# A change to a kernel

A Trainium2 kernel in raw Bass. Each change is traced through the code before it is run; then its result is given, and at the end why.

## The inputs

From the reference program:

~~~python
D_MODEL = 1024
BATCH = 1
SEQ = 256
DEPTH = 1
DEC_BATCH = 1
DEC_SEQ = 1024
PAST_LEN = 128
GRID_W = 64
RW_HEAD = 64
RW_HEADS = D_MODEL // RW_HEAD
RW_WIDTH = RW_HEADS * RW_HEAD
W_RANK = 64
A_RANK = 64
G_RANK = 128
DECAY_SCALE = math.exp(-0.5)
GN_EPS = 64e-5
ATT_HEAD = 128
ATT_Q_HEADS = D_MODEL // ATT_HEAD
ATT_KV_HEADS = 2
ATT_GROUP = ATT_Q_HEADS // ATT_KV_HEADS
ATT_Q = ATT_Q_HEADS * ATT_HEAD
ATT_KV = ATT_KV_HEADS * ATT_HEAD
Q_BLOCK = 128
ROPE_THETA = 10000.0
RMS_EPS = 1e-6
N_BRANCH = 2
D_FF = 4 * D_MODEL
LN_EPS = 1e-5
ALPHA = (2 * DEPTH) ** 0.25
BETA = (8 * DEPTH) ** -0.25
RW_SPLIT = [RW_WIDTH, RW_WIDTH, RW_WIDTH, 2 * W_RANK, 2 * A_RANK, G_RANK]
RW_COLS = sum(RW_SPLIT)
IN_SPLIT = [RW_COLS, ATT_Q, ATT_KV, ATT_KV, N_BRANCH * D_MODEL]
IN_COLS = sum(IN_SPLIT)
kernel_name = 'hybrid_rwkv7_axial_gqa_encoder'
_drawn_inputs = setup_inputs
def setup_inputs(seed: int = 0) -> dict:
    key = jax.random.key(seed)
    ks = iter(jax.random.split(key, 40))
    f32 = jnp.float32
    def nrm(shape, scale):
        return jax.random.normal(next(ks), shape, f32) * scale
    def unif(shape, lo, hi):
        return jax.random.uniform(next(ks), shape, f32, lo, hi)
    L, C, D = DEPTH, RW_WIDTH, D_MODEL
    return {
        'x_prompt': nrm((BATCH, SEQ, D), 1.0),
        'x_sample': nrm((DEC_BATCH, DEC_SEQ, D), 1.0),
        'w_in': nrm((L, D, IN_COLS), D ** -0.5),
        'rw_mu_prev': unif((L, RW_COLS), 0.0, 0.5),
        'rw_mu_next': unif((L, RW_COLS), 0.0, 0.5),
        'rw_w0': nrm((L, 2, C), 0.5) - 1.0,
        'rw_w_up': nrm((L, 2, W_RANK, C), 0.5 * W_RANK ** -0.5),
        'rw_a0': nrm((L, 2, C), 0.5),
        'rw_a_up': nrm((L, 2, A_RANK, C), 0.5 * A_RANK ** -0.5),
        'rw_g_up': nrm((L, G_RANK, C), G_RANK ** -0.5),
        'rw_k_k': 0.85 + nrm((L, C), 0.1),
        'rw_k_a': 1.0 + nrm((L, C), 0.1),
        'rw_r_k': nrm((L, C), 0.1),
        'rw_gn_g': 1.0 + nrm((L, C), 0.1),
        'rw_gn_b': nrm((L, C), 0.01),
        'q_norm': 1.0 + nrm((L, ATT_HEAD), 0.1),
        'k_norm': 1.0 + nrm((L, ATT_HEAD), 0.1),
        'w_proj_rwkv': nrm((L, C, D), BETA * C ** -0.5),
        'w_proj_attn': nrm((L, ATT_Q, D), BETA * ATT_Q ** -0.5),
        'w_out': nrm((L, D, D), BETA * D ** -0.5),
        'ln1_g': 1.0 + nrm((L, D), 0.1),
        'ln1_b': nrm((L, D), 0.01),
        'w_ff1': nrm((L, D, D_FF), BETA * D ** -0.5),
        'w_ff2': nrm((L, D_FF, D), BETA * D_FF ** -0.5),
        'ln2_g': 1.0 + nrm((L, D), 0.1),
        'ln2_b': nrm((L, D), 0.01),
    }
def setup_inputs(seed=0):
    import zlib
    import numpy as np
    out = dict(_drawn_inputs(seed))
    spreads = {}
    factors = {'rw_w0': 2.805,
     'rw_w_up': 8.0,
     'rw_a0': 2.978,
     'rw_a_up': 4.452,
     'rw_k_k': 22.137,
     'rw_k_a': 4.955,
     'rw_gn_g': 6.171,
     'rw_gn_b': 64.0,
     'q_norm': 8.0,
     'k_norm': 8.0,
     'w_proj_attn': 3.366,
     'ln1_b': 5.453,
     'ln2_b': 5.646}
    for name, (base, spread) in spreads.items():
        noise = np.random.default_rng([zlib.crc32(name.encode()), seed]).standard_normal(out[name].shape)
        drawn = base * np.exp(spread * noise) if base else spread * noise
        out[name] = __import__('jax').numpy.asarray(drawn.astype(out[name].dtype))
    for name, factor in factors.items():
        out[name] = (out[name] * factor).astype(out[name].dtype)
    return out
~~~

## The kernel

This version passes the check below. Parts that the changes do not touch are left out, as marked.

~~~python
import math
from contextlib import ExitStack
import concourse.bass as bass
from concourse import mybir
F32 = mybir.dt.float32
ALU = mybir.AluOpType
ACT = mybir.ActivationFunctionType
AX = mybir.AxisListType
D = 1024
KT = D // 128
SEQ_S, SEQ_P = 1024, 256
T = SEQ_S + SEQ_P
SPANS = [(0, 512), (512, 512), (1024, 256)]
PAIRS = 8
CH = 64
# ... lines 16 to 20 left out
QH, KVH, HD = 8, 2, 128
ATT_SCALE = HD ** -0.5
FFN = 8
B_R, B_K, B_V, B_LOW, B_Q, B_AK, B_AV, B_GATE = 0, 8, 16, 24, 27, 35, 37, 39
# ... lines 25 to 31 left out
NCONST = C_CEN + 64
(P_MP, P_MN, P_W0, P_A0, P_KK, P_KA, P_RK, P_GG, P_GB) = (0, 3, 6, 8, 10, 11, 12, 13, 14)
P_OM, P_OKA = 15, 18
NPAIR = 15
G_MP, G_MN, G_QK, G_L1G, G_L1B, G_L2G, G_L2B = 0, 3, 6, 16, 24, 32, 40
NGLOB = 48
G_OM = 48
def dense_block(pe, ps, bank, w, act):
    for j, (t0, n) in enumerate(SPANS):
        for k in range(KT):
            last = pe.matmul(ps[:, bank + j, 0:n], w[:, 128 * k:128 * k + 128], act[:, k, t0:t0 + n],
                             start=(k == 0), stop=(k == KT - 1))
    return last
# ... lines 45 to 50 left out
    for j, (t0, n) in enumerate(SPANS):
        last = pe.matmul(ps[:, bank + j, 0:n], lhsT, src[:, t0:t0 + n], start=True, stop=True)
    return last
class Chain:
    def __init__(self, eng, sem, base=0):
        self.eng, self.sem, self.base, self.n = eng, sem, base, 0
    def __call__(self, ins):
        self.n += 1
        ins.then_inc(self.sem, 1)
    def sync(self):
        self.eng.wait_ge(self.sem, self.base + self.n)
    def then(self, ins):
        self(ins)
        self.sync()
class Stage:
    def __init__(self, nc, tag):
        self.nc, self.tag, self.ctx, self.used = nc, tag, ExitStack(), []
    def __enter__(self):
        self.ctx.__enter__()
        return self
    def __exit__(self, *a):
        self.ctx.__exit__(*a)
        self.nc.clear_and_free_semaphores(self.used)
        self.nc.all_engine_barrier()
    def sb(self, name, *shape):
        return self.ctx.enter_context(self.nc.sbuf_tensor(f"{self.tag}_{name}", list(shape), F32))
    def psum(self):
        return self.ctx.enter_context(self.nc.psum_tensor(f"{self.tag}_ps", [128, 8, 512], F32))
    def sem(self, name):
        self.used.append(self.nc.alloc_semaphore(f"{self.tag}_{name}"))
        return self.used[-1]
    def sems(self, names):
        return [self.sem(n) for n in names.split()]
    def block(self):
        return self.ctx.enter_context(self.nc.Block())
def set_of(ps, bank):
    return ps[:, bank:bank + 3, :].rearrange("p b n -> p (b n)")[:, 0:T]
def load_stage(nc, hbm, xT, cst, glob):
    with Stage(nc, "ld") as st:
        loaded, = st.sems("loaded")
        om, = st.sems("om")
        block = st.block()
        @block.sync
        def _(sp):
            sp.dma_start(cst[:, :], hbm["consts"]).then_inc(loaded, 16)
            sp.dma_start(glob[:, 0:NGLOB], hbm["glob"]).then_inc(loaded, 16)
            sp.dma_start(xT[:, :, :], hbm["xT"].rearrange("(k p) t -> p k t", p=128)).then_inc(loaded, 16)
            sp.wait_ge(loaded, 48)
        @block.vector
        def _(dve):
            ch = Chain(dve, om)
            dve.wait_ge(loaded, 48)
            ch.then(dve.tensor_tensor(glob[:, G_OM:G_OM + 3], glob[:, G_MP:G_MP + 3], glob[:, G_MN:G_MN + 3], ALU.add))
            ch.then(dve.tensor_scalar(glob[:, G_OM:G_OM + 3], glob[:, G_OM:G_OM + 3], -1.0, 1.0, ALU.mult, ALU.add))
def attention_heads(nc, hbm, xT, cst, glob, qs, qp, ks, kp, vt):
    with Stage(nc, "qk") as st:
# ... lines 107 to 110 left out
        ps = st.psum()
        w_ready = st.sems("w_ready0 w_ready1")
        tab_ready, wv_ready = st.sems("tab_ready wv_ready")
        z_ready, sq_ready, zq_done, stat_ready, rt_ready, zn_ready, rot_ready, xc_ready = st.sems(
# ... lines 115 to 118 left out
        block = st.block()
        @block.sync
        def _(sp):
            for sem in (rot_used, rope_done):
                sp.sem_inc(sem, 1)
            def load(s, head):
                sp.dma_start(w[s][:, :], hbm["w_in"][B_Q + head:B_Q + head + 1, :, :].rearrange("a p n -> (a p) n")
                             if isinstance(head, int) else
                             hbm["w_in"][bass.ds(head + B_Q, 1), :, :].rearrange("a p n -> (a p) n")).then_inc(w_ready[s], 16)
            load(0, 0)
            load(1, 1)
            sp.dma_start(cos[:, :], hbm["cos"]).then_inc(tab_ready, 16)
            sp.dma_start(sin[:, :], hbm["sin"]).then_inc(tab_ready, 16)
            sp.dma_start(wv[:, :, :], hbm["w_in"][B_AV:B_AV + 2, :, :].rearrange("a p n -> p a n")).then_inc(wv_ready, 16)
            with sp.Fori(1, nh // 2, 1) as i:
                for s in range(2):
                    sp.wait_ge(z_ready, i * 2 + (s - 1))
                    load(s, i * 2 + s)
            sp.wait_ge(tab_ready, 32)
# ... lines 138 to 160 left out
        def _(act):
            with act.Fori(0, nh // 2, 1) as i:
                for s in range(2):
                    act.wait_ge(z_ready, i * 2 + s + 1)
                    act.activation(sq[s][:, :], set_of(ps, 3 * s), ACT.Square).then_inc(sq_ready, 1)
                for s in range(2):
                    act.wait_ge(stat_ready, i * 2 + s + 1)
                    act.activation(rt[s][:, :], set_of(ps, 3 * s), ACT.Ln, bias=cst[:, C_EPS:C_EPS + 1],
                                   scale=D / HD).then_inc(ln_done, 1)
                    act.wait_ge(ln_done, i * 2 + s + 1)
                    settle(act, passed)
                    act.activation(rt[s][:, :], rt[s][:, :], ACT.Exp, scale=-0.5).then_inc(rt_ready, 1)
            for t in range(T // 128):
                act.wait_ge(v_ready, t + 1)
                act.activation(vt[:, t, :], ps[:, 6 + t % 2, 0:256], ACT.Copy).then_inc(v_used, 1)
        @block.gpsimd
        def _(pool):
            pool.wait_ge(tab_ready, 32)
            with pool.Fori(0, nh // 2, 1) as i:
                for s in range(2):
                    pool.wait_ge(zn_ready, i * 2 + s + 1)
                    pool.wait_ge(rope_done, i * 4 + 1)
                    pool.tensor_tensor(xc[s][:, :], zq[s][:, :], cos[:, :], ALU.mult).then_inc(xc_ready, 1)
        @block.vector
        def _(dve):
            def heads(i, out_s, out_p, h0):
# ... lines 187 to 194 left out
                for s in range(2):
                    dve.wait_ge(rot_ready, n + s + 1)
                    dve.wait_ge(tab_ready, 32)
                    dve.tensor_tensor(tmp[s][:, :], set_of(ps, 3 * s), sin[:, :], ALU.mult).then_inc(rot_used, 1)
# ... lines 199 to 208 left out
def attention_core(nc, hbm, cst, qs, qp, ks, kp, vt):
    with Stage(nc, "at") as st:
# ... lines 211 to 213 left out
        mx, nm, rs, ri = (st.sb(n, 128, 2) for n in ("mx", "nm", "rs", "ri"))
        ps = st.psum()
        (q_staged, s_ready, nm_ready, exp_done, p_ready, t_ready, pT_dve, pT_act, o_ready, o_done, out_done,
         chain, ri_done) = st.sems("q_staged s_ready nm_ready exp_done p_ready t_ready pT_dve pT_act o_ready o_done out_done chain ri_done")
# ... lines 218 to 220 left out
        block = st.block()
# ... lines 222 to 231 left out
        def _(pool):
            pool.sem_inc(o_done, 2)
            pool.sem_inc(t_ready, 2)
            def stage(run, j, g, c):
                pool.wait_ge(s_ready, g + 1)
                pool.tensor_copy(qt[c][:, :], q_at(run, j)).then_inc(q_staged, 1)
            schedule(pool, stage)
        @block.tensor
        def _(pe):
# ... lines 241 to 257 left out
            def values(run, g, c):
                _, _, t0, kv, nk, _ = run
# ... lines 260 to 282 left out
        def _(act):
            act.sem_inc(exp_done, 1)
            def one(run, j, g, c):
                nk = run[4]
                act.wait_ge(nm_ready, g + 1)
                act.wait_ge(t_ready, g + 1)
                act.activation(p[c][:, 0:nk], ps[:, 2 * c:2 * c + 2, :].rearrange("p b n -> p (b n)")[:, 0:nk], ACT.Exp,
                               bias=nm[:, c:c + 1], scale=ATT_SCALE, accum_out=rs[:, c:c + 1]).then_inc(exp_done, 1)
                act.wait_ge(t_ready, g + 3)
                act.wait_ge(o_ready, g + 1)
                act.activation(pT[c][:, SEQ_S // 2:SEQ_S // 2 + nk // 2], ps[:, 5, 0:nk // 2], ACT.Copy).then_inc(pT_act, 1)
            schedule(act, one)
        @block.vector
        def _(dve):
            def probabilities(run, g, c):
                nk = run[4]
                dve.wait_ge(s_ready, g + 2)
                dve.reduce_max(mx[:, c:c + 1], ps[:, 2 * c:2 * c + 2, :].rearrange("p b n -> p (b n)")[:, 0:nk],
                               AX.X).then_inc(chain, 1)
                dve.wait_ge(chain, g + 1)
                dve.tensor_scalar(nm[:, c:c + 1], mx[:, c:c + 1], -ATT_SCALE, None, ALU.mult).then_inc(nm_ready, 1)
                dve.wait_ge(exp_done, g + 2)
                dve.reciprocal(ri[:, c:c + 1], rs[:, c:c + 1]).then_inc(ri_done, 1)
# ... lines 306 to 330 left out
        def _(sp):
            for sem in (s_ready, pT_dve, pT_act, o_ready):
                sp.sem_inc(sem, 1)
            tiles = sum(r[5] for r in runs)
            sp.wait_ge(o_done, tiles + 2)
            sp.dma_start(hbm["o_att"][:, :, 0:SEQ_S], qs[:, :].rearrange("p (h t) -> p h t", t=SEQ_S)).then_inc(out_done, 16)
            sp.dma_start(hbm["o_att"][:, :, SEQ_S:T], qp[:, :].rearrange("p (h t) -> p h t", t=SEQ_P)).then_inc(out_done, 16)
            sp.wait_ge(out_done, 32)
def shift_mix(dve, ch, out, src, mp, mn):
# ... lines 340 to 385 stand in the diff
        lw = [st.sb(f"lw{i}", 128, 256) for i in range(2)]
        pcs = st.sb("pcs", 128, PAIRS, NPAIR + 5)
        resets = st.sb("resets", 128, GT)
        k, r, v, kh, rs, tq, bon = (st.sb(n, 128, T) for n in ("k", "r", "v", "kh", "rs", "tq", "bon"))
        kt = [st.sb(f"kt{d}", 128, T) for d in range(2)]
        a = [[st.sb(f"a{i}{d}", 128, T) for d in range(2)] for i in range(2)]
        cw = [st.sb(f"cw{d}", 128, T) for d in range(2)]
# ... lines 393 to 395 left out
        ldst = st.sb("ldst", 128, T)
        ps = st.psum()
        KH, R = 2 * CH, 3 * CH
        bones = cst[:, C_BONES:C_BONES + 128]
        w_ready, lw_ready = st.sems("wk_ready wr_ready wv_ready"), st.sems("lw_ready0 lw_ready1")
        pc_ready, om_ready, set_up, pc_chain = st.sems("pc_ready om_ready set_up pc_chain")
        z_s, z_p = st.sems("k_s r_s v_s"), st.sems("k_p r_p v_p")
        own = st.sems("own_k own_r own_v")
        mix_s, mix_p = st.sems("mix_ks mix_rs mix_vs"), st.sems("mix_kp mix_rp mix_vp")
        low_ready, low_done, free6, free7 = st.sems("low_ready low_done free6 free7")
# ... lines 406 to 411 stand in the diff
        def used(bank, p, what):
            names = USES[bank]
            n = p * len(names) + names.index(what)
            return n if bank == 7 or (p == 0 and what in names[:4]) else n - 1
        def seg(x, j):
            t0, n = SPANS[j]
            return x[:, t0:t0 + n]
# ... lines 419 to 426 left out
        block = st.block()
        @block.sync
        def _(sp):
            blocks = (B_K, B_R, B_V)
            def weights(c, p):
                sp.dma_start(w[c][:, :], hbm["w_in"][blocks[c] + p]).then_inc(w_ready[c], 16)
            def low_weights(p):
                sp.dma_start(lw[p % 2][:, :], hbm["w_low"][p][:, 0:256]).then_inc(lw_ready[p % 2], 16)
            def send_half(p, d, hf):
# ... lines 436 to 448 stand in the diff
                    send_half(p - 1, 1, 0)
                    send_half(p - 1, 1, 1)
                if 0 < p < PAIRS - 1:
                    sp.wait_ge(low_ready, 6 * p)
                    low_weights(p + 1)
                if p < PAIRS - 1:
                    sp.wait_ge(z_p[0], p + 1)
                    weights(0, p + 1)
                if p:
                    sp.wait_ge(l0_copied, p)
                    sp.wait_ge(l1_copied, p)
                    sp.dma_start(hbm["ld"][p - 1], ldst[:, :]).then_inc(ld_sent, 16)
                    sp.wait_ge(bonus_done, p)
                    sp.dma_start(hbm["bon"][p - 1], bon[:, :]).then_inc(bon_sent, 16)
                if p < PAIRS - 1:
                    for c in (1, 2):
                        sp.wait_ge(z_p[c], p + 1)
                        weights(c, p + 1)
                if p < PAIRS:
                    sp.wait_ge(mix_s[2], p + 1)
# ... lines 469 to 474 stand in the diff
            for i in range(3):
# ... lines 476 to 481 stand in the diff
                    last = pe.matmul(ps[:, bank + j, 0:n], w[c][:, 128 * i:128 * i + 128], xT[:, i, t0:t0 + n],
                                     start=(i == 0), stop=(i == KT - 1))
                if j:
                    last.then_inc((z_s, z_p)[j - 1][c], 1)
            def low_piece(p, which, j):
# ... lines 487 to 492 stand in the diff
                last.then_inc(low_ready, 1)
            def lower(p, d, bank):
                for c in range(NCH):
                    n = slot_of(p, d, c // HC)
                    if c % HC == 0:
                        pe.wait_ge(ub_done, 6 * n + 6)
                    for h in range(2):
                        for half in range(2):
                            ak = ub[n % 3][64 * h:64 * h + 64, c % HC, CH * h + 32 * half:CH * h + 32 * half + 32]
                            kh_ = ub[n % 3][64 * h:64 * h + 64, c % HC, KH + 32 * half:KH + 32 * half + 32]
                            lhsT, rhs = (ak, kh_) if d == 0 else (kh_, ak)
                            at = 64 * h + 32 * half
                            last = pe.matmul(ps[at:at + 32, bank + c // 16, 32 * (c % 16):32 * (c % 16) + 32], lhsT, rhs,
                                             start=True, stop=True)
                    if c % HC == HC - 1:
                        last.then_inc(l_done, 1)
            def square_sums(p, bank, j):
# ... lines 510 to 517 stand in the diff
                low_piece(p, 0, 0)
                span(0, 0, 1)
                low_piece(p, 0, 1)
                if p:
                    pe.wait_ge(bonus_done, p)
                    lower(p - 1, 0, 3)
# ... lines 524 to 530 stand in the diff
                    pe.wait_ge(free6, used(6, p, "L"))
                    pe.wait_ge(free7, used(7, p, "a0"))
                    lower(p - 1, 1, 6)
# ... lines 534 to 537 left out
                pe.wait_ge(w_ready[2], 16 * p + 16)
                pe.wait_ge(mix_s[0], p + 1)
# ... lines 540 to 545 left out
                pe.wait_ge(mix_p[0], p + 1)
                span(2, 0, 2)
                square_sums(p, 6, 2)
                pe.wait_ge(mix_s[1], p + 1)
# ... lines 550 to 559 stand in the diff
            def sigmoids(p, which, j):
                n = SPANS[j][1]
                act.wait_ge(low_ready, 6 * p + 3 * which + j + 1)
                for d in range(2):
                    b = (P_W0, P_A0)[which] + d
                    act.activation(seg((cw, a[p % 2])[which][d], j), ps[:, 6 + d, 0:n], ACT.Sigmoid,
                                   bias=pcs[:, p, b:b + 1]).then_inc((free6, free7)[d], 1)
            def scale_own(p, c, x, part):
                s = pcs[:, p, P_OM + (1, 0, 2)[c]:P_OM + (1, 0, 2)[c] + 1]
                bank = (0, 3, 0)[c]
                act.wait_ge((z_s, z_p)[part][c], p + 1)
                if part == 0:
                    act.activation(x[:, 0:SEQ_S], ps[:, bank:bank + 2, :].rearrange("p b n -> p (b n)"), ACT.Copy,
                                   scale=s).then_inc(own[c], 1)
                else:
                    act.activation(x[:, SEQ_S:T], ps[:, bank + 2, 0:SEQ_P], ACT.Copy, scale=s).then_inc(own[c], 1)
            def logs(p, bank, j):
                act.wait_ge(ss_ready, 3 * p + j + 1)
                act.activation(seg(rs, j), ps[:, bank, 0:SPANS[j][1]], ACT.Ln).then_inc((free6, free7)[bank - 6], 1)
            def lower_out(p, d):
# ... lines 580 to 591 stand in the diff
                after(act, e_done, 4 * p)
                sigmoids(p, 0, 0)
                after(act, kh_done, p)
                scale_own(p, 0, k, 0)
                sigmoids(p, 0, 1)
                if p:
                    lower_out(p - 1, 0)
                scale_own(p, 0, k, 1)
                sigmoids(p, 0, 2)
                if p:
                    lower_out(p - 1, 1)
                act.wait_ge(mix_s[0], p + 1)
                act.wait_ge(mix_p[0], p + 1)
                act.activation(tq[:, :], k[:, :], ACT.Square, scale=pcs[:, p, P_KK:P_KK + 1]).then_inc(sq_done, 1)
# ... lines 606 to 612 left out
                after(act, bonus_done, p)
# ... lines 614 to 618 left out
                act.wait_ge(free6, used(6, p + 1, "w0"))
                act.wait_ge(free7, used(7, p + 1, "w0"))
                act.activation(rs[:, :], rs[:, :], ACT.Exp, scale=-0.5).then_inc(rs_done, 1)
                act.wait_ge(scan_done, 10 * p + 10)
                for d in range(2):
# ... lines 624 to 631 stand in the diff
                pool.memset(x[:, :, 0:1], 1.0).then_inc(set_up, 1)
            pool.memset(resets[:, :], 1.0).then_inc(pc_chain, 1)
            pool.wait_ge(pc_chain, 1)
            pool.memset(resets[:, :].rearrange("p (c n) -> p c n", n=CH)[:, :, 0:1], 0.0).then_inc(set_up, 1)
        @block.vector
        def _(dve):
            ch = Chain(dve, chain)
            dve.wait_ge(pc_ready, 16)
            om = pcs[:, :, P_OM:P_OM + 3]
            ch.then(dve.tensor_tensor(om, pcs[:, :, P_MP:P_MP + 3], pcs[:, :, P_MN:P_MN + 3], ALU.add))
            ch(dve.tensor_scalar(om, om, -1.0, 1.0, ALU.mult, ALU.add))
# ... lines 643 to 648 stand in the diff
                spans = ((0, SEQ_S, ps[:, bank:bank + 2, :].rearrange("p b n -> p (b n)")), (SEQ_S, T, ps[:, bank + 2, 0:SEQ_P]))
                for part in parts:
                    at, end, z = spans[part]
                    n = end - at
                    dve.wait_ge(own[c], 2 * p + part + 1)
                    ch(dve.scalar_tensor_tensor(x[:, at + 1:end], z[:, 0:n - 1], mp, x[:, at + 1:end], ALU.mult, ALU.add))
                ch.sync()
                for part in parts:
                    at, end, z = spans[part]
                    n = end - at
                    dve.scalar_tensor_tensor(x[:, at:end - 1], z[:, 1:n], mn, x[:, at:end - 1], ALU.mult, ALU.add).then_inc(
                        (mix_s, mix_p)[part][c], 1)
            def mixed(p, c):
                dve.wait_ge(mix_s[c], p + 1)
                dve.wait_ge(mix_p[c], p + 1)
# ... lines 664 to 687 left out
            for p in range(PAIRS):
# ... lines 689 to 693 left out
                dve.wait_ge(free6, used(6, p, "w2") + 1)
                dve.wait_ge(free7, used(7, p, "w2") + 1)
# ... lines 696 to 718 left out
                ch.then(dve.tensor_scalar(rs[:, :], rs[:, :], 1e12, pcs[:, p, P_KK:P_KK + 1], ALU.min, ALU.mult))
                dve.tensor_tensor(kh[:, :], rs[:, :], k[:, :], ALU.mult).then_inc(kh_done, 1)
                mixed(p, 2)
                dve.wait_ge(bonus_ready, p + 1)
                dve.tensor_tensor(bon[:, :], set_of(ps, 3), v[:, :], ALU.mult).then_inc(bonus_done, 1)
                dve.wait_ge(kh_done, p + 1)
            products(PAIRS - 1, 0)
            products(PAIRS - 1, 1)
# ... lines 727 to 733 stand in the diff
        ld = [st.sb(f"ld{i}", 128, 120, 32) for i in range(2)]
        inv = [st.sb(f"inv{i}", 128, 32, 4, 32) for i in range(2)]
        flip = st.sb("flip", 128, 32, 4, 32)
        tmp = st.sb("tmp", 128, 4 * 240)
        back = [st.sb(f"back{i}", 128, 120, 32) for i in range(2)]
        ps = st.psum()
        w_ready, ld_ready = st.sems("w0 w1 w2"), st.sems("ld_ready0 ld_ready1")
# ... lines 741 to 753 stand in the diff
        def nth(piece):
            return ORDER.index(piece)
        def rows_of(b):
            return 40 * BATCH[b][1]
        block = st.block()
        @block.sync
        def _(sp):
            def lower(b):
                p0, n = BATCH[b]
                sp.dma_start(ld[b % 2][:, 0:40 * n, :].rearrange("p (q u) n -> p q (u n)", q=n),
                             hbm["ld"][p0:p0 + n].rearrange("q p n -> p q n")).then_inc(ld_ready[b % 2], 16)
            def inverses(b, i):
                p0, n = BATCH[b]
                for d in range(2):
# ... lines 768 to 795 stand in the diff
                n, bank = rows_of(b), 6 + at % 2
                if at >= 2:
                    pe.wait_ge(t_copied, at - 1)
# ... lines 799 to 803 left out
                else:
                    if g % 8 == 0:
                        pe.wait_ge((inverted, flipped)[g // 8], b + 1)
                    for i in range(4):
                        src = (inv[b % 2], flip)[g // 8][0:n, 4 * (g % 8) + i].rearrange("p q c -> p (q c)")
# ... lines 809 to 815 stand in the diff
                for j, (t0, n) in enumerate(SPANS):
                    for i in range(KT):
                        last = pe.matmul(ps[:, 3 * (b % 2) + j, 0:n], w[b % 3][:, 128 * i:128 * i + 128], xT[:, i, t0:t0 + n],
                                         start=(i == 0), stop=(i == KT - 1))
                    if j == 2:
                        last.then_inc(z_ready, 1)
                    for what in SLOTS.get(3 * b + j, ()):
                        piece(at, *what)
                        at += 1
        @block.scalar
        def _(act):
            def piece(at, b, kind, g):
                n, bank = rows_of(b), 6 + at % 2
                act.wait_ge(t_ready, at + 1)
                if kind == "fwd":
                    if b == 2 and g == 0:
                        act.wait_ge(t_copied, nth((0, "back", 15)) + 1)
                    act.activation(inv[b % 2][0:n, 4 * g:4 * g + 4].rearrange("p r q c -> p (r q c)"), ps[0:n, bank, :],
                                   ACT.Copy).then_inc(t_copied, 1)
                else:
# ... lines 836 to 838 left out
                    act.activation(back[g // 8][:, 0:n, x:x + 4].rearrange("p u r -> p r u"),
                                   ps[:, bank, :].rearrange("p (r u) -> p r u", r=4)[:, :, 0:n], ACT.Copy).then_inc(t_copied, 1)
                    if g == 1:
# ... lines 842 to 854 stand in the diff
        @block.vector
        def _(dve):
            ch = Chain(dve, chain)
            def mask(b):
                n = rows_of(b)
                dve.wait_ge(ld_ready[b % 2], 16 * (b // 2) + 16)
                dve.tensor_tensor(ld[b % 2][:, 0:n, :], ld[b % 2][:, 0:n, :],
# ... lines 862 to 867 stand in the diff
                dve.wait_ge(t_copied, nth((b, "fwd", 7)) + 1)
                for q in range(4):
                    ch(dve.memset(x[0:n].rearrange("p r q c -> p (r q c)")[:, 32 * q:4096:129], 1.0))
                ch.sync()
                for s in range(1, 31):
                    m = 31 - s
                    t = tmp[0:n, 0:4 * m * s].rearrange("p (r q c) -> p r q c", q=4, r=m)
                    ch.then(dve.tensor_tensor(t, x[0:n, s + 1:32, :, s:s + 1].broadcast_to([n, m, 4, s]),
# ... lines 876 to 883 left out
def state_stage(nc, hbm, cst, pv, oR):
    with Stage(nc, "rc") as st:
# ... lines 886 to 896 left out
        ps = st.psum()
# ... lines 898 to 900 left out
        ub_ready = st.sems("ub_ready0 ub_ready1 ub_ready2")
        nb_ready = st.sems("nb_ready0 nb_ready1 nb_ready2")
        set_up, sc_ready, masked, kt_done, v_ready, v_done, x_ready, w_done, n_ready, nf_done = st.sems(
            "set_up sc_ready masked kt_done v_ready v_done x_ready w_done n_ready nf_done")
        bd_ready, b_ready, b_done, u_ready, u_done, s_ready, t_done, s_done, o_ready, o_done = st.sems(
# ... lines 906 to 918 left out
        block = st.block()
# ... lines 920 to 1035 left out
        def _(act):
            def transposes(g, q):
                n = 4 * g + q
                act.wait_ge(masked, n + 1)
                act.activation(KTt[g % 2][:, 2 * q:2 * q + 2, :, :], score_view(ps, q, 128, CH), ACT.Copy).then_inc(kt_done, 1)
            def evict(g):
                for h in range(2):
                    rows = slice(64 * h, 64 * h + 64)
                    act.activation(X[g % 2][rows, :, 1 - h, :], ps[rows, UB, :].rearrange("p (u n) -> p u n", n=CH),
                                   ACT.Copy).then_inc(v_done, 1)
# ... lines 1046 to 1050 left out
            for g in range(NSTEP):
                act.wait_ge(x_ready, g + 1)
                act.activation(Wt[:, :, :], ps[:, CB, 0:256].rearrange("p (u n) -> p u n", n=32), ACT.Copy, scale=-1.0).then_inc(w_done, 1)
# ... lines 1054 to 1069 left out
        def _(pool):
            for i in range(3):
                pool.tensor_copy(ub[i][:, :, 5 * CH:6 * CH], ident64.unsqueeze(1).broadcast_to([128, U, CH])).then_inc(set_up, 1)
        @block.vector
        def _(dve):
# ... lines 1075 to 1110 left out
            def outputs(g):
                q, i = 4 * (g // NCH), g % NCH
                dve.wait_ge(o_ready, g + 1)
                for d in range(2):
                    c = chunk(g, d)
                    dst = oR[:, q:q + 4, CH * c:CH * c + CH]
# ... lines 1117 to 1142 left out
def merge_stage(nc, hbm, cst, oR, merged):
    with Stage(nc, "mg") as st:
        w = [st.sb(f"w{j}", 128, D) for j in range(2)]
        oA = st.sb("oA", 128, KT, T)
        gate = [st.sb(f"gate{j}", 128, T) for j in range(2)]
        gd, wg, pcs = st.sb("gd", 128, T), st.sb("wg", 128, PAIRS, 128), st.sb("pcs", 128, PAIRS, NPAIR)
        bon = st.sb("bon", 128, T)
        sq, rt = st.sb("sq", 128, T), st.sb("rt", 128, T)
        ps = st.psum()
        bones = cst[:, C_BONES:C_BONES + 128]
        w_ready, gate_ready = (st.sems(f"{n}0 {n}1") for n in ("w_ready", "gate_ready"))
        in_ready, low_ready, bon_ready = st.sems("in_ready low_ready bon_ready")
        z_ready, gated, added, sq_done, var_ready, ln_done, rt_done, g_ready, scaled, biased, normed = st.sems(
# ... lines 1156 to 1158 left out
        block = st.block()
        @block.sync
        def _(sp):
            def weights(i):
                sp.dma_start(w[i % 2][:, :], hbm["w_merge"][order(i)]).then_inc(w_ready[i % 2], 16)
            def gates(i):
# ... lines 1165 to 1187 left out
        def _(pe):
            def piece(bank, lhsT, src, j, done):
                t0, n = SPANS[j]
# ... lines 1191 to 1216 left out
        def _(act):
            for i in range(KT):
                if i:
                    act.wait_ge(var_ready, 3 * i)
                act.activation(sq[:, :], oR[:, i, :], ACT.Square).then_inc(sq_done, 1)
                for j, (t0, n) in enumerate(SPANS):
                    act.wait_ge(var_ready, 3 * i + j + 1)
                    if i and j == 0:
                        act.wait_ge(scaled, 3 * i)
                    act.activation(rt[:, t0:t0 + n], ps[:, 6, 0:n], ACT.Ln, bias=cst[:, C_EPS + 1:C_EPS + 2],
                                   scale=1.0 / CH).then_inc(ln_done, 1)
                    act.wait_ge(ln_done, 3 * i + j + 1)
                    act.activation(rt[:, t0:t0 + n], rt[:, t0:t0 + n], ACT.Exp, scale=-0.5).then_inc(rt_done, 1)
# ... lines 1230 to 1256 left out
def tail_stage(nc, hbm, cst, glob, xT, merged, acc):
    with Stage(nc, "tl") as st:
# ... lines 1259 to 1264 left out
        ps = st.psum()
        w_ready = st.sems("w_ready0 w_ready1 w_ready2")
# ... lines 1267 to 1355 left out
        block = st.block()
# ... lines 1357 to 1455 left out
        def _(act):
# ... lines 1457 to 1479 left out
            def affine(q, k):
                g, b = (G_L1G, G_L1B) if q < N2H0 else (G_L2G, G_L2B)
                act.wait_ge(scaled, 8 * q + k + 1)
                act.activation(rows(q, k), rows(q, k), ACT.Identity, bias=glob[:, b + k:b + k + 1],
                               scale=glob[:, g + k:g + k + 1]).then_inc(normed, 1)
# ... lines 1485 to 1512 left out
        def _(dve):
            def add_weights(n, which):
                a = lambda i, j: weights_of(n, i, j)
                if which == 1:
                    dve.wait_ge(w_ready[n % 3], 16 * (n // 3) + 16)
# ... lines 1518 to 1546 left out
            def gather(n, i, j, b, ready, done, first, before=None):
# ... lines 1548 to 1552 left out
                if first and (what == "out" or g % FFN == 0):
                    at = H * half_of(n) + Q * j
                    dve.scalar_tensor_tensor(y, xT[:, p + 4 * i, at:at + Q], ALPHA, bank(n, b), ALU.mult, ALU.add).then_inc(done, 1)
# ... lines 1556 to 1582 left out
            def scale(q, k):
# ... lines 1584 to 1650 left out
def encoder_layer(nc, hbm):
# ... lines 1652 to 1654 left out
        hbm[name] = nc.dram_tensor(name, shape, F32).ap()
    with ExitStack() as ctx:
        def sb(name, *shape):
            return ctx.enter_context(nc.sbuf_tensor(name, list(shape), F32))
        xT = sb("xT", 128, KT, T)
        cst = sb("cst", 128, NCONST)
        glob = sb("glob", 128, NGLOB + 3)
        load_stage(nc, hbm, xT, cst, glob)
        with ExitStack() as a:
# ... lines 1664 to 1667 left out
            vt = sa("vt", 128, T // 128, KVH * HD)
            attention_heads(nc, hbm, xT, cst, glob, qs, qp, ks, kp, vt)
            attention_core(nc, hbm, cst, qs, qp, ks, kp, vt)
        with ExitStack() as a:
# ... lines 1672 to 1680 stand in the diff
            merge_stage(nc, hbm, cst, oR, merged)
            tail_stage(nc, hbm, cst, glob, xT, merged, oR)
def constants():
# ... lines 1684 to 1696 left out
        at = C_MSK + 128 * d
# ... lines 1698 to 1717 left out
def lay_out(inp):
# ... lines 1719 to 1728 left out
    gates = a["w_in"][B_GATE:]
# ... lines 1730 to 1758 left out
    hbm = {name: nc.dram_tensor(f"in_{name}", a.shape, mybir.dt.from_np(a.dtype), kind="ExternalInput").ap()
           for name, a in arrays.items()}
# ... lines 1761 to 1765 left out
~~~

## The check

Each version is built for the chip and then run in the instruction-level simulator with its race detector on. The run must end, and the outputs must be finite and agree with the reference within bounds. A version can fail by a data race, a semaphore race, a deadlock, NaN or inf, wrong values, a read of memory that it has not written, or a refusal by the build. The simulator fills memory that was never written with NaN and refuses most reads of bytes that still belong to an earlier tile.

## Change 1, to the kernel above

~~~diff
--- before.py
+++ after.py
@@ -340,46 +340,7 @@
     for a, b in ((0, SEQ_S), (SEQ_S, T)):
         ch.then(dve.scalar_tensor_tensor(out[:, a + 1:b], src[:, a:b - 1], mp, out[:, a + 1:b], ALU.mult, ALU.add))
         ch.then(dve.scalar_tensor_tensor(out[:, a:b - 1], src[:, a + 1:b], mn, out[:, a:b - 1], ALU.mult, ALU.add))
-def low_rank_stage(nc, hbm, xT, glob, low):
-    with Stage(nc, "lr") as st:
-        w = [st.sb(f"w{i}", 128, D) for i in range(3)]
-        gd = st.sb("gd", 128, T)
-        ps = st.psum()
-        w_ready = st.sems("w0 w1 w2")
-        z_ready, om_done, mixed, chain, gd_sent = st.sems("z_ready om_done mixed chain gd_sent")
-        dst = (low[0], low[1], gd)
-        block = st.block()
-        @block.sync
-        def _(sp):
-            for c in range(3):
-                sp.dma_start(w[c][:, :], hbm["w_in"][B_LOW + c]).then_inc(w_ready[c], 16)
-            sp.wait_ge(om_done, 5)
-            sp.dma_start(hbm["gd"], gd[:, :]).then_inc(gd_sent, 16)
-            sp.wait_ge(gd_sent, 16)
-        @block.tensor
-        def _(pe):
-            for c in range(3):
-                pe.wait_ge(w_ready[c], 16)
-                if c == 2:
-                    pe.wait_ge(mixed, 1)
-                dense_block(pe, ps, 3 * (c % 2), w[c], xT).then_inc(z_ready, 1)
-        @block.scalar
-        def _(act):
-            for c in range(3):
-                act.wait_ge(z_ready, c + 1)
-                act.activation(dst[c][:, :], set_of(ps, 3 * (c % 2)), ACT.Copy, scale=glob[:, G_OM + c:G_OM + c + 1]).then_inc(om_done, 1)
-            act.wait_ge(mixed, 3)
-            act.activation(low[0][:, :], low[0][:, :], ACT.Tanh).then_inc(om_done, 1)
-            act.activation(gd[:, :], gd[:, :], ACT.Sigmoid).then_inc(om_done, 1)
-        @block.vector
-        def _(dve):
-            ch = Chain(dve, chain)
-            for c in range(3):
-                dve.wait_ge(om_done, c + 1)
-                shift_mix(dve, ch, dst[c], set_of(ps, 3 * (c % 2)), glob[:, G_MP + c:G_MP + c + 1],
-                          glob[:, G_MN + c:G_MN + c + 1])
-                dve.sem_inc(mixed, 1)
-def scaled_stage(nc, hbm, xT, cst, low, pv):
+def scaled_stage(nc, hbm, xT, cst, glob, low, pv):
     with Stage(nc, "ra") as st:
         HC = NCH // 2
         w = [st.sb(f"w{c}", 128, D) for c in range(3)]
@@ -406,6 +367,8 @@
         sq_done, ss_ready, ln_done, rs_done, scan_done, e_done = st.sems("sq_done ss_ready ln_done rs_done scan_done e_done")
         kh_done, bsum, bonus_ready, bonus_done, ub_done = st.sems("kh_done bsum bonus_ready bonus_done ub_done")
         l_done, l0_copied, chain = st.sems("l_done l0_copied chain")
+        lz_ready, l_own, l_mixed, l_tanh = st.sems("lz_ready l_own l_mixed l_tanh")
+        gate_ready, gate_done, gate_sent = st.sems("gate_ready gate_done gate_sent")
         ub_sent = st.sems("ub_sent0 ub_sent1 ub_sent2")
         v_sent, bon_sent, ld_sent, l1_copied = st.sems("v_sent bon_sent ld_sent l1_copied")
         USES = {6: ("w0", "w1", "w2", "L", "a0", "a1", "a2", "ss0", "ss2"), 7: ("w0", "w1", "w2", "a0", "a1", "a2", "ss1")}
@@ -436,13 +399,20 @@
                 n = slot_of(p, d, hf)
                 sp.wait_ge(ub_done, 6 * n + 6)
                 sp.dma_start(hbm["ub"][p, d][:, HC * hf:HC * hf + HC, CH:5 * CH], ub[n % 3][:, :, :]).then_inc(ub_sent[n % 3], 16)
+            for c in range(2):
+                sp.dma_start(w[c][:, :], hbm["w_in"][B_LOW + c]).then_inc(w_ready[c], 16)
             sp.dma_start(pcs[:, :, 0:NPAIR], hbm["pcols"]).then_inc(pc_ready, 16)
-            weights(0, 0)
             low_weights(0)
-            weights(1, 0)
             weights(2, 0)
             low_weights(1)
+            for c in range(2):
+                sp.wait_ge(lz_ready, c + 1)
+                weights(c, 0)
             for p in range(PAIRS + 1):
+                if p == PAIRS:
+                    for c in range(2):
+                        sp.wait_ge(z_p[c], PAIRS)
+                        sp.dma_start(w[c][:, :], hbm["w_gate"][c]).then_inc(w_ready[c], 16)
                 if p:
                     send_half(p - 1, 0, 0)
                     send_half(p - 1, 0, 1)
@@ -469,6 +439,10 @@
                     sp.wait_ge(mix_p[2], p + 1)
                     for d in range(2):
                         sp.dma_start(hbm["ub"][p, d][:, :, 0:CH], v[:, :].rearrange("p (c n) -> p c n", n=CH)).then_inc(v_sent, 16)
+            for c in range(2):
+                sp.wait_ge(gate_done, c + 1)
+                sp.dma_start(hbm["gates"][c], (tq, rs)[c][:, :]).then_inc(gate_sent, 16)
+            sp.wait_ge(gate_sent, 32)
             sp.wait_ge(v_sent, 32 * PAIRS)
             sp.wait_ge(bon_sent, 16 * PAIRS)
             sp.wait_ge(ld_sent, 16 * PAIRS)
@@ -476,6 +450,12 @@
                 sp.wait_ge(ub_sent[i], 16 * len(range(i, 4 * PAIRS, 3)))
         @block.tensor
         def _(pe):
+            def whole(c, bank):
+                for j, (t0, n) in enumerate(SPANS):
+                    for i in range(KT):
+                        last = pe.matmul(ps[:, bank + j, 0:n], w[c][:, 128 * i:128 * i + 128], xT[:, i, t0:t0 + n],
+                                         start=(i == 0), stop=(i == KT - 1))
+                return last
             def span(c, bank, j):
                 t0, n = SPANS[j]
                 for i in range(KT):
@@ -487,6 +467,8 @@
                 t0, n = SPANS[j]
                 after(pe, free6, used(6, p, "wa"[which] + str(j)))
                 after(pe, free7, used(7, p, "wa"[which] + str(j)))
+                if p == 0 and j == 0:
+                    pe.wait_ge((l_tanh, l_mixed)[which], 1 + which)
                 for d in range(2):
                     last = pe.matmul(ps[:, 6 + d, 0:n], lw[p % 2][64 * d:64 * d + 64, 128 * which:128 * which + 128],
                                      low[which][64 * d:64 * d + 64, t0:t0 + n], start=True, stop=True)
@@ -510,8 +492,12 @@
                 t0, n = SPANS[j]
                 pe.wait_ge((free6, free7)[bank - 6], used(bank, p, f"ss{j}"))
                 pe.matmul(ps[:, bank, 0:n], bones, tq[:, t0:t0 + n], start=True, stop=True).then_inc(ss_ready, 1)
+            for c in range(2):
+                pe.wait_ge(w_ready[c], 16)
+                whole(c, 3 * c).then_inc(lz_ready, 1)
+            pe.wait_ge(l_mixed, 1)
             for p in range(PAIRS):
-                pe.wait_ge(w_ready[0], 16 * p + 16)
+                pe.wait_ge(w_ready[0], 16 * p + 32)
                 after(pe, mix_s[2], p)
                 span(0, 0, 0)
                 pe.wait_ge(lw_ready[p % 2], 16 * (p // 2) + 16)
@@ -524,7 +510,9 @@
                 after(pe, mix_p[2], p)
                 span(0, 0, 2)
                 low_piece(p, 0, 2)
-                pe.wait_ge(w_ready[1], 16 * p + 16)
+                pe.wait_ge(w_ready[1], 16 * p + 32)
+                if p == 0:
+                    pe.wait_ge(l_mixed, 2)
                 after(pe, l0_copied, p)
                 span(1, 3, 0)
                 if p:
@@ -550,10 +538,17 @@
                 pe.wait_ge(mix_p[1], p + 1)
                 pe.wait_ge(bsum, p + 1)
                 wide(pe, ps, 3, bones, bon).then_inc(bonus_ready, 1)
-            pe.wait_ge(bonus_done, PAIRS)
-            lower(PAIRS - 1, 0, 3)
+            pe.wait_ge(w_ready[0], 16 * PAIRS + 32)
+            pe.wait_ge(mix_s[2], PAIRS)
+            pe.wait_ge(mix_p[2], PAIRS)
+            whole(0, 0).then_inc(gate_ready, 1)
             pe.wait_ge(free6, used(6, PAIRS, "w0"))
             pe.wait_ge(free7, used(7, PAIRS, "w0"))
+            lower(PAIRS - 1, 0, 6)
+            pe.wait_ge(w_ready[1], 16 * PAIRS + 32)
+            pe.wait_ge(bonus_done, PAIRS)
+            whole(1, 3).then_inc(gate_ready, 1)
+            pe.wait_ge(l0_copied, PAIRS)
             lower(PAIRS - 1, 1, 6)
         @block.scalar
         def _(act):
@@ -580,12 +575,18 @@
                 act.wait_ge(l_done, 4 * p + 2 * d + 2)
                 if p and d == 0:
                     act.wait_ge(ld_sent, 16 * p)
-                bank = (3, 6)[d]
+                bank = 6 if d or p == PAIRS - 1 else 3
                 act.activation(ldst[:, 640 * d:640 * d + 640], ps[:, bank:bank + 2, :].rearrange("p b n -> p (b n)")[:, 0:640],
                                ACT.Copy, scale=-1.0).then_inc((l0_copied, l1_copied)[d], 1)
                 if d:
                     act.wait_ge(l1_copied, p + 1)
                     act.sem_inc(free6, 1)
+            for c in range(2):
+                act.wait_ge(lz_ready, c + 1)
+                act.activation(low[c][:, :], set_of(ps, 3 * c), ACT.Copy, scale=glob[:, G_OM + c:G_OM + c + 1]).then_inc(l_own, 1)
+                if c == 0:
+                    act.wait_ge(l_mixed, 1)
+                    act.activation(low[0][:, :], low[0][:, :], ACT.Tanh).then_inc(l_tanh, 1)
             act.wait_ge(om_ready, 1)
             act.wait_ge(set_up, 5)
             for p in range(PAIRS):
@@ -624,8 +625,11 @@
                     src = cw[d][:, :].rearrange("p (c n) -> p c n", n=CH)
                     act.activation(Q[d][:, :, 1:CH + 1], src, ACT.Exp, scale=DECAY_SCALE).then_inc(e_done, 1)
                     act.activation(P[d][:, :, 1:CH + 1], src, ACT.Exp, scale=-DECAY_SCALE).then_inc(e_done, 1)
-            lower_out(PAIRS - 1, 0)
-            lower_out(PAIRS - 1, 1)
+            act.wait_ge(kh_done, PAIRS)
+            for c in range(2):
+                act.wait_ge(gate_ready, c + 1)
+                act.activation((tq, rs)[c][:, :], set_of(ps, 3 * c), ACT.Sigmoid).then_inc(gate_done, 1)
+                lower_out(PAIRS - 1, c)
         @block.gpsimd
         def _(pool):
             for x in (*P, *Q):
@@ -643,6 +647,10 @@
             ch.then(dve.tensor_scalar(pcs[:, :, P_OKA:P_OKA + 1], pcs[:, :, P_KA:P_KA + 1], -1.0, 1.0, ALU.mult, ALU.add))
             dve.sem_inc(om_ready, 1)
             dve.wait_ge(set_up, 5)
+            for c in range(2):
+                dve.wait_ge(l_own, c + 1)
+                shift_mix(dve, ch, low[c], set_of(ps, 3 * c), glob[:, G_MP + c:G_MP + c + 1], glob[:, G_MN + c:G_MN + c + 1])
+                dve.sem_inc(l_mixed, 1)
             def mix(p, c, x, parts):
                 bank, j = (0, 3, 0)[c], (1, 0, 2)[c]
                 mp, mn = (pcs[:, p, q + j:q + j + 1] for q in (P_MP, P_MN))
@@ -727,7 +735,7 @@
             ch.sync()
 def pv_at(d, p, c):
     return 160 * d + NCH * p + c
-def gate_stage(nc, hbm, xT, cst):
+def gate_stage(nc, hbm, xT, cst, glob):
     with Stage(nc, "rg") as st:
         w = [st.sb(f"w{i}", 128, D) for i in range(3)]
         gate = [st.sb(f"gate{i}", 128, T) for i in range(2)]
@@ -741,13 +749,17 @@
         z_ready, gate_done, masked, t_ready, t_copied, flipped, inverted, chain = st.sems(
             "z_ready gate_done masked t_ready t_copied flipped inverted chain")
         gate_sent, back_sent = st.sems("gate_sent0 gate_sent1"), st.sems("back_sent")[0]
+        l_own, l_mixed, l_chain = st.sems("l_own l_mixed l_chain")
         ident = cst[:, C_ID:C_ID + 128]
+        NB = 2 * KT - 1
+        def source(b):
+            return hbm["w_in"][B_LOW + 2] if b == 0 else hbm["w_gate"][b + 1]
         BATCH = ((0, 3), (3, 3), (6, 2))
         SLOTS = {}
-        for b, first, n in ((0, 0, 4), (1, 4, 4), (2, 23, 2)):
+        for b, first, n in ((0, 0, 4), (1, 4, 4), (2, 22, 2)):
             for i in range(n):
                 SLOTS.setdefault(first + i, []).extend((b, "fwd", g) for g in range(8 // n * i, 8 // n * i + 8 // n))
-        for b, first, n in ((0, 15, 8), (1, 26, 8), (2, 37, 8)):
+        for b, first, n in ((0, 14, 8), (1, 25, 8), (2, 35, 8)):
             for i in range(n):
                 SLOTS.setdefault(first + i, []).extend((b, "back", g) for g in range(2 * i, 2 * i + 2))
         ORDER = [piece for s in sorted(SLOTS) for piece in SLOTS[s]]
@@ -768,28 +780,31 @@
                     dst = hbm["nb"] if i == d else hbm["rb"]
                     sp.dma_start(dst[p0:p0 + n, d].rearrange("q p n -> p q n"),
                                  back[i][:, 0:40 * n, :].rearrange("p (q e u) n -> p q e (u n)", q=n, e=2)[:, :, d]).then_inc(back_sent, 16)
+            def finished(b):
+                for bat in range(3):
+                    for i in range(2):
+                        piece = (bat, "back", 8 * i + 7)
+                        if [s for s in SLOTS if piece in SLOTS[s]][0] // 3 + 1 == b:
+                            sp.wait_ge(t_copied, nth(piece) + 1)
+                            inverses(bat, i)
             lower(0)
             for i in range(3):
-                sp.dma_start(w[i][:, :], hbm["w_gate"][i]).then_inc(w_ready[i], 16)
+                sp.dma_start(w[i][:, :], source(i)).then_inc(w_ready[i], 16)
             lower(1)
-            for b in range(2 * KT):
-                if b + 3 < 2 * KT:
+            for b in range(NB):
+                if b + 3 < NB:
                     sp.wait_ge(z_ready, b + 1)
-                    sp.dma_start(w[b % 3][:, :], hbm["w_gate"][b + 3]).then_inc(w_ready[b % 3], 16)
+                    sp.dma_start(w[b % 3][:, :], source(b + 3)).then_inc(w_ready[b % 3], 16)
                 if b == 4:
                     sp.wait_ge(t_copied, nth((0, "fwd", 7)) + 1)
                     lower(2)
-                for bat in range(3):
-                    for i in range(2):
-                        at = nth((bat, "back", 8 * i + 7))
-                        if [s for s in SLOTS if (bat, "back", 8 * i + 7) in SLOTS[s]][0] // 3 + 1 == b:
-                            sp.wait_ge(t_copied, at + 1)
-                            inverses(bat, i)
+                finished(b)
                 sp.wait_ge(gate_done, b + 1)
-                sp.dma_start(hbm["gates"][b], gate[b % 2][:, :]).then_inc(gate_sent[b % 2], 16)
+                sp.dma_start(hbm["gates"][b + 1] if b else hbm["gd"], gate[b % 2][:, :]).then_inc(gate_sent[b % 2], 16)
+            finished(NB)
             sp.wait_ge(back_sent, 16 * 12)
             for i in range(2):
-                sp.wait_ge(gate_sent[i], 16 * KT)
+                sp.wait_ge(gate_sent[i], 16 * len(range(i, NB, 2)))
         @block.tensor
         def _(pe):
             def piece(at, b, kind, g):
@@ -809,7 +824,7 @@
                         last = pe.transpose(ps[:, bank, 128 * i:128 * i + n], src, ident[0:n, 0:n])
                 last.then_inc(t_ready, 1)
             at = 0
-            for b in range(2 * KT):
+            for b in range(NB):
                 pe.wait_ge(w_ready[b % 3], 16 * (b // 3) + 16)
                 if b >= 2:
                     pe.wait_ge(gate_done, b - 1)
@@ -842,13 +857,18 @@
                         act.wait_ge(inverted, b + 1)
                         act.activation(flip[0:n], inv[b % 2][0:n].rearrange("p r q c -> p c q r"), ACT.Copy).then_inc(flipped, 1)
             at = 0
-            for b in range(2 * KT):
+            for b in range(NB):
                 for j in range(3):
                     if j == 2:
                         act.wait_ge(z_ready, b + 1)
                         if b >= 2:
                             act.wait_ge(gate_sent[b % 2], 16 * (b // 2))
-                        act.activation(gate[b % 2][:, :], set_of(ps, 3 * (b % 2)), ACT.Sigmoid).then_inc(gate_done, 1)
+                        if b:
+                            act.activation(gate[b % 2][:, :], set_of(ps, 3 * (b % 2)), ACT.Sigmoid).then_inc(gate_done, 1)
+                        else:
+                            act.activation(gate[0][:, :], set_of(ps, 0), ACT.Copy, scale=glob[:, G_OM + 2:G_OM + 3]).then_inc(l_own, 1)
+                            act.wait_ge(l_mixed, 1)
+                            act.activation(gate[0][:, :], gate[0][:, :], ACT.Sigmoid).then_inc(gate_done, 1)
                     for what in SLOTS.get(3 * b + j, ()):
                         piece(at, *what)
                         at += 1
@@ -862,6 +882,10 @@
                                   cst[:, C_STR:C_STR + 32].unsqueeze(1).broadcast_to([128, n, 32]), ALU.mult).then_inc(masked, 1)
             mask(0)
             mask(1)
+            lc = Chain(dve, l_chain)
+            dve.wait_ge(l_own, 1)
+            shift_mix(dve, lc, gate[0], set_of(ps, 0), glob[:, G_MP + 2:G_MP + 3], glob[:, G_MN + 2:G_MN + 3])
+            dve.sem_inc(l_mixed, 1)
             for b in range(3):
                 n, x = rows_of(b), inv[b % 2]
                 after(dve, inverted, b)
@@ -1672,9 +1696,8 @@
             pv = a.enter_context(nc.sbuf_tensor("pv", [128, 2 * PAIRS * NCH], F32))
             with ExitStack() as b:
                 low = [b.enter_context(nc.sbuf_tensor(f"low{i}", [128, T], F32)) for i in range(2)]
-                low_rank_stage(nc, hbm, xT, glob, low)
-                scaled_stage(nc, hbm, xT, cst, low, pv)
-            gate_stage(nc, hbm, xT, cst)
+                scaled_stage(nc, hbm, xT, cst, glob, low, pv)
+            gate_stage(nc, hbm, xT, cst, glob)
             oR = a.enter_context(nc.sbuf_tensor("oR", [128, KT, T], F32))
             state_stage(nc, hbm, cst, pv, oR)
             merged = a.enter_context(nc.sbuf_tensor("merged", [128, KT, T], F32))
~~~

### Trace

1. The diff, hunk by hunk.
 - `low_rank_stage` is removed; `scaled_stage` gains `glob`.
 - New semaphores are `lz_ready l_own l_mixed l_tanh gate_ready gate_done gate_sent`.
 - sync: w[0], w[1] first take `B_LOW + c`, then block weights after `lz_ready`; at p == PAIRS they take `w_gate[c]`; gates leave from tq and rs.
 - tensor: `whole` on banks 0-2 and 3-5; w_ready thresholds rise by 16; gates at the end; the last `lower(…, 0)` moves to bank 6.
 - scalar: the low copies, Tanh, last bank 6, gate Sigmoids.
 - vector: two `shift_mix` calls.
 - `gate_stage`: NB = 15, `source(b)`, moved SLOTS, `finished`, and block 0 as gd.

2. w_ready counts. w[0] receives low (16), block p=0 (32), block p (16p+32), gate (16*8+32 = 160). The tensor queue waits 16, then `16 * p + 32`, then 160. w[1] is the same. w[2] has no low load and keeps `16 * p + 16`. Overwrite order: `weights(c, 0)` follows `lz_ready >= c+1`, incremented by the last matmul of `whole(c)`. The skill's tensor page says matmuls complete in program order, so that covers every read. The gate load waits `z_p[c] >= 8`, the last span of block 7. These close.

3. Start of the tensor queue: whole(0,0), whole(1,3), then `l_mixed >= 1` before span(0,0,0) rewrites bank 0. Vector's `dve.sem_inc(l_mixed, 1)` follows shift_mix, whose `ch.then` waits on each op, so bank 0-2 reads are over. Scalar's read of the banks precedes through l_own. Banks 3-5 wait `l_mixed >= 2` before span(1,3,0). Bank conflict: scalar copies banks 0-2 while tensor writes 3-5; disjoint. Scalar's copy for c=1 reads banks 3-5 after Tanh; vector waits l_own 2.

4. low[0]: copy (l_own), mix in place (l_mixed 1), Tanh (l_tanh 1). low_piece(0,0,0) waits `l_tanh >= 1`; low_piece(0,1,0) waits `l_mixed >= 2`, from `(l_tanh, l_mixed)[which], 1 + which`. Later j come behind in queue order. Could vector deadlock? It waits set_up 5 from gpsimd, whose memsets show no wait on these semaphores. Scalar then waits om_ready, already incremented before the mixes. No cycle. glob's G_OM was written in load_stage; a barrier follows. C_MSK and other constants are untouched.

5. Is chain's count upset by added shift_mix calls? Each `ch` call increments the same `chain`, and sync uses `base + n`; the printed vector uses of it are all through ch, with adds in program order. A literal wait on `chain` elsewhere would break, but the printed lines have none.

6. The initial `free6`/`free7`: `used(6, 0, "w0")` is 0, and no new increment touches them. Tail: `used(6, 8, "w0")` = 8*9+0-1 = 71; each pair adds 9 less the missing L for p=0, so 71 is everything in pairs 0..7. free7: 8*7 = 56. The tensor waits on both before `lower(7, 0, 6)`, which writes banks 6 and 7 (40 blocks of 32... 20 chunks, `c // 16` gives bank 6 and 7). Good.

7. Last ldst: lower_out(7,0) copies banks 6:8 with l_done >= 4*7+2 = 30, and l0_copied becomes 8. The tensor then waits `l0_copied >= PAIRS` before `lower(7,1,6)`. lower_out(7,1) waits l_done 32. Before d=0, `ld_sent >= 16*7` protects ldst. The sync engine waits l0_copied and l1_copied p=8 for the send. Fine.

8. Does the tail's order deadlock? Tensor: w_ready[0] 160 needs sync at p == 8 past z_p[0] 8 and z_p[1] 8. Sync reaches it after its p=7 work: `mix_s[2] >= 8`, `mix_p[2] >= 8`, all from pair 7. Then sync does the send_halves, which wait ub_done of pair 7 from `products(PAIRS - 1, …)`. Sync at p=8 issues both gate loads first. Tensor whole(0,0) waits mix_s[2], mix_p[2] for banks 0-2: square sums and v mix use 0-2; those mixes are the last vector reads there, and the scalar reads precede them by own. Then lower(7,0) waits ub_done, with slots n%3 recycled after ub_sent by sync's sends, which come at the loop head. The slots for pair 7 are 4 in number, n=28..31; the fourth needs the first sent, and its send_half(7,0,0) waits only ub_done. However the tensor must also have read a slot before refill: tensor reads n=28 in lower(7,0,6), after whole(0), free6, free7, none of which need vector's products(7,1). No cycle.

9. Banks 3-5 for whole(1,3): `bonus_done >= 8` follows vector's read of `set_of(ps, 3)`. Wide's own matmuls precede. The r mix and scalar's own copies precede the bonus. Formerly lower(7,0) used 3; that no longer does. Closed.

10. tq and rs as gate outputs. Scalar waits `kh_done >= 8`, after vector's `rs * k` read. tq's readers: square_sums on the tensor, finished before ss_ready, hence before Ln, rs and kh_done. Yet tq may have a further vector use, in the unprinted 696-718 region, e.g. as scratch for the bonus or products; `products` is partly in left-out lines 664-687. Nothing printed reads tq after kh. gate_done counts 1, 2; sync waits each and sends, then `gate_sent >= 32`. The gates sit after sync's p=8 iteration, which needs l0_copied and l1_copied 8, hence scalar's whole tail; no sync action is needed by scalar there except `ld_sent >= 112`, sent at p=7. No cycle.

11. `gate_stage` slots. NB = 15 gives 3*15 = 45 slots, 0..44. Back batch 2 occupies 35..42, back 1 25..32, back 0 14..21, fwd 2 at 22 and 23. Order: fwd 2 follows back 0 (21), and scalar's `t_copied >= nth((0,"back",15)) + 1` precedes it in its own queue. The last piece (2,"back",15) is at slot 42, 42//3+1 = 15 = NB, so `finished(NB)` sends it; (2,"back",7) at 38 gives 13. Back 0: 17 gives 6, 21 gives 8; back 1: 28 gives 10, 32 gives 11. All six are sent, two DMAs each: 12*16, matching `16 * 12`. No sequence cycle: back-buffer reuse waits rest on left-out lines 836-838, which compare against back_sent; the send for batch 0's second half comes at b=8, before batch 1's start at slot 25 in block 8. Sync sends it before waiting gate_done 9. Good.

12. Batch 2 first back at slot 35 is block 11; batch 1's second half goes out at b=11, `finished(11)` before gate_done 12. back[0] of batch 1 goes at 10. Sync reaches b=11 after gate_done 11 (block 10). No cycle. Inversion of batch 2 needs vector only, plus fwd at 22-23.

13. gd block. Scalar in block 0, j=2, copies gate[0], then waits l_mixed, stalling its t_copied pieces. Slot order: scalar's pieces at slots 0, 1 precede. Vector: mask(0), mask(1), then l_own. Does mask(1) wait on something scalar-held? ld_ready[1], from `lower(1)` behind only w loads. Tensor: block 2 waits `gate_done >= 1` before reusing banks 0-2, given after the mix. Pieces use 6 and 7. Inverses by vector begin after the mix. No cycle. `l_chain` is separate from `chain`, so no count collides.

14. gate_sent: even b counts 8, odd 7, as `len(range(i, NB, 2))`. gates rows 2..15 come from `source(b) = w_gate[b+1]`, rows 0 and 1 from the earlier stage, whose sync waits `gate_sent >= 32`. w_ready thresholds `16*(b//3)+16`, with three buffers, hold. gd read later by merge is written here.

15. Forecast: the counts hold on each traced path. The riskiest new access is the gate Sigmoid into tq and rs while vector runs its last products; `act.wait_ge(kh_done, PAIRS)` closes it for the printed readers, leaving the left-out lines as residual risk. A pass is expected.

Verdict before the run: it passes the check (chance of passing: 73 in 100).

### Result

The version passed the check. It also gave the right result on a Trainium2 chip.

## Why change 1 passed

A near version deadlocked:

~~~text
DeadlockException: Deadlock detected!
simulate(): machine quiescent with 5 timeline(s) still parked — deadlock:
  The program has branches, so an instruction said to be still to come may never run.
  Core 0: SP is stuck at I-5514 (EventSemaphore, just after kernel.py:801): rg_back_sent (Sem115) is 160 and must be >= 192. Everything found on this core that adds to it has run; SP I-5507 (DMACopy, kernel.py:781) is the last in program order.
[cut]
~~~

From that version to this one:

~~~diff
--- before.py
+++ after.py
@@ -781,4 +781,11 @@
                     sp.dma_start(dst[p0:p0 + n, d].rearrange("q p n -> p q n"),
                                  back[i][:, 0:40 * n, :].rearrange("p (q e u) n -> p q e (u n)", q=n, e=2)[:, :, d]).then_inc(back_sent, 16)
+            def finished(b):
+                for bat in range(3):
+                    for i in range(2):
+                        piece = (bat, "back", 8 * i + 7)
+                        if [s for s in SLOTS if piece in SLOTS[s]][0] // 3 + 1 == b:
+                            sp.wait_ge(t_copied, nth(piece) + 1)
+                            inverses(bat, i)
             lower(0)
             for i in range(3):
@@ -792,12 +799,8 @@
                     sp.wait_ge(t_copied, nth((0, "fwd", 7)) + 1)
                     lower(2)
-                for bat in range(3):
-                    for i in range(2):
-                        at = nth((bat, "back", 8 * i + 7))
-                        if [s for s in SLOTS if (bat, "back", 8 * i + 7) in SLOTS[s]][0] // 3 + 1 == b:
-                            sp.wait_ge(t_copied, at + 1)
-                            inverses(bat, i)
+                finished(b)
                 sp.wait_ge(gate_done, b + 1)
                 sp.dma_start(hbm["gates"][b + 1] if b else hbm["gd"], gate[b % 2][:, :]).then_inc(gate_sent[b % 2], 16)
+            finished(NB)
             sp.wait_ge(back_sent, 16 * 12)
             for i in range(2):
~~~

The riskiest place is the last send of inverses in `gate_stage`. The blocks fall to `NB = 2 * KT - 1` = 15, so the loop runs b = 0 to 14. A half batch leaves when `// 3 + 1 == b`. Batch 2 occupies slots 35 to 42: its piece 7 sits in slot 38, which gives 13, and piece 15 in slot 42, which gives 15. No trip of the loop has b = 15. `finished(NB)` after the loop makes that call, waits for `t_copied`, and issues the two last copies.

Before the change the last piece sat in slot 37 + 7 = 44, which also gives 15. There `range(2 * KT)` reached b = 15, and that protected the same test.

The near version differs only by lacking `finished(NB)` and holding the test inline. Five calls of `inverses` issued ten copies, 10 * 16 = 160, while `sp.wait_ge(back_sent, 16 * 12)` asks for 192. The message shows exactly 160 against 192 and says that everything found that adds to it has run. The deciding rule comes from the code: each of the six half batches must match one value of b that is executed. The count of 16 per completed DMA agrees with the Trainium skill's DMA page.

The trace in hindsight. The forecast was right. Step 11 decided it: it put the last piece in slot 42, got 15 = NB, named `finished(NB)`, and matched six calls of two DMAs to `16 * 12`.

Step 6 is false in "40 blocks of 32": 20 chunks give 20 column blocks per direction. Step 8 is false in "square sums and v mix use 0-2": `(free6, free7)[bank - 6]` puts the square sums in banks 6 and 7; the v part is right, since `span(2, 0, 2)` uses bank 2. Step 8 also overstates the wait for `w_ready[0]` 160: at p == PAIRS sync issues that load after the wait on `z_p[0]` and before the wait on `z_p[1]`. Step 10 is false in "no sync action is needed by scalar there except": `act.wait_ge(gate_ready, c + 1)` also needs, through the tensor queue, the `w_gate` loads that sync issues at p == PAIRS. They stand at the head of that iteration, before its waits on `l0_copied` and `l1_copied`, so they close no cycle.

Steps 5, 8, 10 and 11 rested partly on left-out lines. Step 15 ranked the reuse of tq and rs first, whose readers are partly unprinted. The passing run settles in the simulator that no race or deadlock arises there.

To carry over. When a software-pipelined loop loses a trip and its slots move, recompute the trip at which every deferred send fires, the last above all, and check that the sends executed add up to the final semaphore wait.
